# A change to a kernel

A Trainium2 kernel in raw Bass. Each change is traced through the code before it is run; then its result is given, and at the end why.

## The inputs

From the reference program:

~~~python
D_MODEL = 1024
BATCH = 1
SEQ = 1024
DEPTH = 1
CHUNK = 64
Q_BLOCK = 128
DIFF_HEADS = 4
DIFF_DH = 64
DIFF_QK_W = DIFF_HEADS * 2 * DIFF_DH
DIFF_V_W = DIFF_HEADS * 2 * DIFF_DH
GLA_HEADS = 4
GLA_DK = 64
GLA_DV = 128
GLA_QK_W = GLA_HEADS * GLA_DK
GLA_V_W = GLA_HEADS * GLA_DV
GLA_RANK = 16
GLA_GATE_NORM = 16.0
IN_WIDTHS = (DIFF_QK_W, DIFF_QK_W, DIFF_V_W,
             GLA_QK_W, GLA_QK_W, GLA_V_W, GLA_V_W, GLA_RANK,
             D_MODEL, D_MODEL)
IN_WIDTH = sum(IN_WIDTHS)
N_EXPERTS = 32
TOP_K = 4
D_FF = D_MODEL
SWIGLU_LIMIT = 7.0
SWIGLU_ALPHA = 1.702
MOE_BLOCK = 128
N_MOD = 6
EPS = 1e-6
kernel_name = 'hybrid_diffattn_gla_moe_block'
_drawn_inputs = setup_inputs
def setup_inputs(seed: int = 0) -> dict:
    key = jax.random.key(seed)
    ks = jax.random.split(key, 26)
    f32 = jnp.float32
    L, D, E, F = DEPTH, D_MODEL, N_EXPERTS, D_FF
    def nrm(k, shape, scale):
        return jax.random.normal(k, shape, f32) * scale
    return {
        'x': nrm(ks[0], (BATCH, SEQ, D), 1.0),
        'c': nrm(ks[1], (BATCH, D), 1.0),
        'w_ada': nrm(ks[2], (L, D, N_MOD * D), D ** -0.5),
        'b_ada': nrm(ks[3], (L, N_MOD * D), 0.02),
        'norm1_g': 1.0 + nrm(ks[4], (L, D), 0.1),
        'w_in': nrm(ks[5], (L, D, IN_WIDTH), D ** -0.5),
        'lambda_q1': nrm(ks[6], (L, DIFF_DH), 0.1),
        'lambda_k1': nrm(ks[7], (L, DIFF_DH), 0.1),
        'lambda_q2': nrm(ks[8], (L, DIFF_DH), 0.1),
        'lambda_k2': nrm(ks[9], (L, DIFF_DH), 0.1),
        'diff_norm_g': 1.0 + nrm(ks[10], (L, 2 * DIFF_DH), 0.1),
        'w_alpha_up': nrm(ks[11], (L, GLA_RANK, GLA_QK_W), GLA_RANK ** -0.5),
        'b_alpha': nrm(ks[12], (L, GLA_QK_W), 0.1),
        'gla_norm_g': 1.0 + nrm(ks[13], (L, GLA_DV), 0.1),
        'w_branch_diff': nrm(ks[14], (L, DIFF_V_W, D), DIFF_V_W ** -0.5),
        'w_branch_gla': nrm(ks[15], (L, GLA_V_W, D), GLA_V_W ** -0.5),
        'w_out': nrm(ks[16], (L, D, D), D ** -0.5),
        'norm2_g': 1.0 + nrm(ks[17], (L, D), 0.1),
        'w_router': nrm(ks[18], (L, D, E), D ** -0.5),
        'b_router': nrm(ks[19], (L, E), 0.01),
        'w_gate_up': nrm(ks[20], (L, E, D, 2 * F), D ** -0.5),
        'b_gate_up': nrm(ks[21], (L, E, 2 * F), 0.01),
        'w_down': nrm(ks[22], (L, E, F, D), F ** -0.5),
        'b_down': nrm(ks[23], (L, E, D), 0.01),
        'final_norm_g': 1.0 + nrm(ks[24], (D,), 0.1),
    }
def setup_inputs(seed=0):
    import zlib
    import numpy as np
    out = dict(_drawn_inputs(seed))
    spreads = {}
    factors = {'lambda_q1': 125.968,
     'lambda_k2': 142.472,
     'b_gate_up': 8.0,
     'b_down': 8.0,
     'lambda_k1': 5.047}
    for name, (base, spread) in spreads.items():
        noise = np.random.default_rng([zlib.crc32(name.encode()), seed]).standard_normal(out[name].shape)
        drawn = base * np.exp(spread * noise) if base else spread * noise
        out[name] = jnp.asarray(drawn.astype(out[name].dtype))
    for name, factor in factors.items():
        out[name] = (out[name] * factor).astype(out[name].dtype)
    return out
~~~

## The kernel

This version passes the check below. Parts that the changes do not touch are left out, as marked.

~~~python
import math
from contextlib import ExitStack
import concourse.bass as bass
from concourse import mybir
F32 = mybir.dt.float32
F32R = mybir.dt.float32r
I32 = mybir.dt.int32
U32 = mybir.dt.uint32
ALU = mybir.AluOpType
ACT = mybir.ActivationFunctionType
AX = mybir.AxisListType.X
P = 128
D = 1024
# ... lines 14 to 29 left out
N = 512
# ... lines 31 to 42 left out
def wait_apart(eng, sem, value):
    eng.wait_ge(sem, value)
    eng.sem_inc(PASSED[0], 1)
class Count:
    def __init__(self, eng, sem, base=0):
        self.eng, self.sem, self.base, self.n = eng, sem, base, 0
# ... lines 49 to 64 left out
def phase_modulate(nc, m):
    sem, sb = m.sem, m.scoped
# ... lines 67 to 70 left out
    SMALL = C_ROWS + VEC_ROWS + KT + 2
    G_COL = C_ROWS + VEC_ROWS
    with ExitStack() as ctx:
        small = sb(ctx, "small_rows", [SMALL, P], F32)
        cols = sb(ctx, "small_columns", [P, SMALL], F32)
# ... lines 76 to 87 left out
        ps = pv[:, 1, P:P + SMALL]
# ... lines 89 to 140 left out
        def _(act):
# ... lines 142 to 149 left out
            for half in range(2):
                for t in range(half * NT // 2, (half + 1) * NT // 2):
# ... lines 152 to 154 left out
                    act.activation(sq[:], xt[:, t], ACT.Square, accum_out=st[:, 0, t:t + 1]).then_inc(sumsq_done, 1)
# ... lines 156 to 178 left out
        def _(pool):
            pool.memset(m.ident[:], 0.0).then_inc(const_done, 1)
            pool.wait_ge(const_done, 1)
            pool.affine_select(out=m.ident[:], in_=m.ident[:], compare_op=ALU.not_equal, fill=1.0, base=0,
# ... lines 183 to 190 left out
        def _(dve):
            dve.wait_ge(small_turned, 1)
            dve.tensor_copy(cols[:], ps).then_inc(cols_done, 1)
# ... lines 194 to 249 left out
        def _(pe):
# ... lines 251 to 265 left out
            def turn(k):
                if k >= TURNED:
                    pe.wait_ge(kept, k - TURNED + 1)
                for t in range(NT):
                    if k == 0:
                        pe.wait_ge(xn_done, t + 1)
                    ins = pe.transpose(pt[:, k % TURNED, t * P:(t + 1) * P], xt[:, t, k * P:(k + 1) * P], m.ident[:])
# ... lines 273 to 275 left out
            pe.transpose(ps, small[:], m.ident[0:SMALL, 0:SMALL]).then_inc(small_turned, 1)
# ... lines 277 to 288 left out
def load_w_in(m, eng, q, done):
    w = m.w_in[0].rearrange("(k p) n -> p k n", p=P)
    eng.dma_start(m.win_raw[:, q % 2], w[:, :, W_IN_COLUMNS[q]:W_IN_COLUMNS[q] + N]).then_inc(done, 16)
# ... lines 292 to 294 left out
def phase_project(nc, m):
    sem, sb = m.sem, m.scoped
    with ExitStack() as ctx:
# ... lines 298 to 304 left out
        ps = m.psum(ctx, "ps1", [P, 4, N])
# ... lines 306 to 368 left out
        def _(act):
# ... lines 370 to 375 left out
            for q in range(CHUNKS):
                for x in range(UNITS):
# ... lines 378 to 384 left out
                    if q == SWISH:
                        act.activation(outb[:, x % 4], ps[:, x % 4], ACT.Sigmoid).then_inc(sigm, 1)
                    else:
                        if q == SWISH + 1 and x == 0:
                            act.wait_ge(evac, q * UNITS)
                        act.activation(outb[:, x % 4], ps[:, x % 4], ACT.Copy).then_inc(evac, 1)
# ... lines 391 to 394 left out
        def _(dve):
# ... lines 396 to 413 left out
            for q in range(CHUNKS):
                for x in range(UNITS):
# ... lines 416 to 424 left out
                    if q == SWISH:
                        dve.wait_ge(sigm, x + 1)
                        dve.tensor_tensor(outb[:, x % 4], ps[:, x % 4], outb[:, x % 4], ALU.mult).then_inc(evac, 1)
# ... lines 428 to 433 left out
        def _(pe):
# ... lines 435 to 442 left out
            for q in range(CHUNKS):
                b = q % 2
                for x in range(UNITS):
# ... lines 446 to 450 left out
                    for k in range(KT):
# ... lines 452 to 460 left out
                        ins = three(pe, ps[:, x % 4], a, w, k == 0, k == KT - 1)
                    ins.then_inc(unit, 1)
def phase_attention(nc, m):
    sem, sb = m.sem, m.scoped
    G = 4
    with ExitStack() as ctx:
# ... lines 467 to 482 left out
        nrm = sb(ctx, "a_nrm", [P, 3, 2 * NT], F32)
# ... lines 484 to 514 left out
        sumsq = sem("a_sumsq")
# ... lines 516 to 541 left out
        def fill_of(i0, n):
            return AHEAD[i0] + FILLED.index(n)
# ... lines 544 to 554 left out
        def _(sp):
# ... lines 556 to 558 left out
            sp.sem_inc(pv, U)
# ... lines 560 to 602 left out
        def _(pe):
# ... lines 604 to 615 left out
            def turn_of(i0, b, i):
# ... lines 617 to 619 left out
                for c in range(i + 1):
                    ins = pe.transpose(pT[:, c * P:(c + 1) * P], at[:, c * P:(c + 1) * P], m.ident[:])
# ... lines 622 to 652 left out
            def turn_out(i0, g):
                pe.wait_ge(normed, U // G * i0 + g + 1)
                pe.wait_ge(lo, U // G * i0 + g + 1)
                for j in range(G):
                    ins = pe.transpose(pQ[:, j], on[:, g % 2, j], m.ident[:])
                ins.then_inc(turned_o, 1)
            pe.sem_inc(biased, 2)
            pe.sem_inc(kept_done, 1)
            pe.sem_inc(lo, 1)
# ... lines 662 to 694 left out
        def _(dve):
            dve.sem_inc(gate_lo, 1)
# ... lines 697 to 723 left out
            def body(i0):
                v = Count(dve, vec, start + PER * i0)
                def bias_of(b, i):
# ... lines 727 to 730 left out
                    for p in range(2):
                        wait_apart(dve, score, 2 * u + p + 1)
                        dve.tensor_tensor_reduce(out=pr[:, s, p, 0:L], in0=pS[:, p, 0:L], in1=table, scale=1.0, scalar=-3.0e38,
                                                 op0=ALU.add, op1=ALU.max, accum_out=mx[:, s, p:p + 1]).then_inc(biased, 1)
# ... lines 735 to 751 left out
                def norm_of(g):
# ... lines 753 to 755 left out
                    dve.tensor_tensor(on[:, g % 2], kept[:, units], nrm[:, 2, units].unsqueeze(2).to_broadcast([P, G, DV]), ALU.mult).then_inc(normed, 1)
# ... lines 757 to 795 left out
        def _(act):
# ... lines 797 to 815 left out
            act.sem_inc(gate_hi, 1)
            act.sem_inc(aT_done, 1)
            act.sem_inc(turned, 1)
            act.sem_inc(turned_o, 2)
            def body(i0):
                def exp_of(b, i):
# ... lines 822 to 825 left out
                    for p in range(2):
                        act.activation(pr[:, s, p, 0:L], pr[:, s, p, 0:L], ACT.Exp, bias=nb[:, s, p:p + 1], scale=DH ** -0.5,
                                       accum_out=sm[:, s, p:p + 1]).then_inc(exped, 1)
# ... lines 829 to 833 left out
                def square_of(b, i):
                    u = of(b, i) + U * i0
                    act.wait_ge(kept_done, u + 2)
                    act.wait_ge(sumsq, u + 1)
                    act.activation(sq[:], kept[:, of(b, i)], ACT.Square, accum_out=nrm[:, 0, of(b, i):of(b, i) + 1]).then_inc(sumsq, 1)
# ... lines 839 to 867 left out
                act.wait_ge(sumsq, U * i0 + U + 1)
                act.activation(nrm[:, 1], nrm[:, 0], ACT.Ln, scale=1.0 / DV, bias=m.eps[:, 0:1]).then_inc(logd, 1)
                act.wait_ge(logd, i0 + 1)
                act.activation(nrm[:, 2], nrm[:, 1], ACT.Exp, scale=-0.5).then_inc(rstd, 1)
# ... lines 872 to 880 left out
            act.sem_inc(sumsq, 1)
            head_pairs(act, body)
def phase_gla(nc, m):
    sem, sb = m.sem, m.scoped
    HALF = NT // 2
    with ExitStack() as ctx:
# ... lines 887 to 1037 left out
        def _(pe):
# ... lines 1039 to 1051 left out
            def turn(a, b):
                pe.wait_ge(scaled_done, 3 * a + 4)
                for j in range(4):
                    ins = pe.transpose(pT[:, j], qs[:, b, j // 2, (j % 2) * P:(j % 2 + 1) * P], m.ident[:])
# ... lines 1056 to 1078 left out
            def turn_out(t):
# ... lines 1080 to 1082 left out
                for h in range(HEADS):
                    ins = pe.transpose(pQ[t % 2][:].rearrange("p a n -> p (a n)")[:, h * P:(h + 1) * P], on[:, t % 2, h], m.ident[:])
                ins.then_inc(turned_o, 1)
            def branch(q, half, to):
                cols = slice(half * N, (half + 1) * N)
                pe.wait_ge(wa_lo, WEIGHTS_OF.index(q) + 1)
# ... lines 1089 to 1112 left out
            pe.sem_inc(gated, 1)
            pe.sem_inc(exp_done, 1)
# ... lines 1115 to 1131 left out
        def _(act):
# ... lines 1133 to 1153 left out
            def squares(t, b):
                act.wait_ge(delta, 2 * t + 2)
                act.wait_ge(summed, t + 1)
                act.activation(sq[:, b].rearrange("p (b a) n -> p a b n", a=2), pO[:, :, 0:2], ACT.Square).then_inc(squared, 1)
# ... lines 1158 to 1172 left out
            act.sem_inc(summed, 2)
# ... lines 1174 to 1203 left out
        def _(dve):
            dve.memset(att[:], 0.0).then_inc(att_set, 1)
            dve.memset(state[:], 0.0).then_inc(state_done, 2)
            dve.sem_inc(masked, 2)
            dve.sem_inc(scaled_done, 1)
# ... lines 1209 to 1288 left out
def load_branches(m, eng, b, cols, done):
    for j, w in enumerate((m.w_branch_diff, m.w_branch_gla)):
        eng.dma_start(m.wb_raw[:, b, j], w[0].rearrange("(k p) n -> p k n", p=P)[:, :, cols]).then_inc(done, 16)
def phase_merge(nc, m, merged):
    sem, sb = m.sem, m.scoped
    with ExitStack() as ctx:
# ... lines 1295 to 1302 left out
        ps = m.psum(ctx, "ps3", [P, 2, 2, N])
# ... lines 1304 to 1324 left out
        def _(sp):
            sp.sem_inc(lo, 4)
# ... lines 1327 to 1364 left out
        def _(dve):
# ... lines 1366 to 1371 left out
            def rest(n, b):
                q = ORDER[n]
                dve.wait_ge(gate_on, n + 1)
                for half in range(2):
# ... lines 1376 to 1378 left out
                    for j in range(2):
                        of = ps[:, half, j] if j in branches_of(n) else m.early[:, q, cols]
# ... lines 1381 to 1387 left out
        def _(pe):
            pe.sem_inc(scaled, 4)
            for n in range(KT):
                b = n % 2
                pe.wait_ge(wlo, n + 1)
                for half in range(2):
# ... lines 1394 to 1396 left out
                    for j in branches_of(n):
                        oH, oL = ((m.aTH, m.aTL), (m.gTH, m.gTL))[j]
                        for k in range(HEADS):
                            kk = j * HEADS + k
                            ins = three(pe, ps[:, half, j], (wH[:, b, kk], wL[:, b, kk]), (oH[:, k, cols], oL[:, k, cols]), k == 0, k == HEADS - 1)
                    ins.then_inc(unit, 1)
def routing_tiles(m, ctx, name, rank_ps=None):
    r, sb, sem = Memory(), m.scoped, m.sem
# ... lines 1405 to 1416 left out
    r.ps = m.psum(ctx, name + "_ps", [P, 4, P])
# ... lines 1418 to 1486 left out
def keep_weights(dve, v, m, r, t, n):
    high, low, again = (m.wc3[j * NE:(j + 1) * NE, t] for j in range(3))
    dve.wait_ge(r.wc_out, n + 1)
    v.inc(dve.tensor_copy(high, r.ps[0:NE, 1]))
    v.step(dve.tensor_copy(again, r.ps[0:NE, 1]))
    dve.tensor_tensor(low, r.ps[0:NE, 1], high.bitcast(F32), ALU.subtract).then_inc(r.wc_kept, 1)
# ... lines 1493 to 1501 left out
def turn_weights(pe, m, r, t, n):
# ... lines 1503 to 1505 left out
    pe.transpose(r.ps[0:NE, 1], r.wc[:, t % 2], m.ident[:]).then_inc(r.wc_out, 1)
# ... lines 1507 to 1517 left out
def phase_out(nc, m):
    sem, sb = m.sem, m.scoped
    with ExitStack() as ctx:
# ... lines 1521 to 1525 left out
        nrm = sb(ctx, "o_nrm", [P, NT, 4], F32)
# ... lines 1527 to 1534 left out
        ps = m.psum(ctx, "ps4", [P, 2, D])
# ... lines 1536 to 1555 left out
        added = sem("o_added")
        sumsq = sem("o_sumsq")
# ... lines 1558 to 1568 left out
        def _(sp):
            for k in range(KT):
                if k < OUT_AHEAD:
                    sp.sem_inc(raw_in[k], 16)
# ... lines 1573 to 1580 left out
            for t in range(NT):
# ... lines 1582 to 1585 left out
                sp.wait_ge(added, t + 1)
# ... lines 1587 to 1595 left out
        def _(act):
# ... lines 1597 to 1607 left out
            for t in range(NT):
                if t:
                    turned_out(t - 1)
                act.wait_ge(added, t + 1)
                act.activation(sq[:], x2[:, t % 2], ACT.Square, accum_out=nrm[:, t, 0:1]).then_inc(sumsq, 1)
                act.wait_ge(sumsq, t + 1)
                act.activation(nrm[:, t, 1:2], nrm[:, t, 0:1], ACT.Sqrt, scale=1.0 / D, bias=m.eps[:, 0:1]).then_inc(rooted, 1)
# ... lines 1615 to 1639 left out
        def _(dve):
# ... lines 1641 to 1651 left out
            for t in range(NT):
# ... lines 1653 to 1659 left out
                dve.tensor_tensor(x2[:, b], ps[:, b], m.mod[:, 0:D], ALU.mult).then_inc(resid, 1)
                dve.wait_ge(resid, t + 1)
                dve.tensor_tensor(x2[:, b], x2[:, b], xt[:, b], ALU.add).then_inc(added, 1)
# ... lines 1663 to 1666 left out
                dve.reciprocal(nrm[:, t, 2:3], nrm[:, t, 1:2]).then_inc(rstd, 1)
                dve.wait_ge(rstd, t + 1)
                dve.scalar_tensor_tensor(out=h2[:, b], in0=x2[:, b], scalar=nrm[:, t, 2:3], in1=m.mod[:, 2 * D:3 * D], op0=ALU.mult, op1=ALU.mult).then_inc(norm, 1)
# ... lines 1670 to 1681 left out
        def _(pe):
            def product(t):
# ... lines 1684 to 1687 left out
                for half, k in order:
# ... lines 1689 to 1697 left out
                    ins = three(pe, ps[:, t % 2, cols], (m.mTH[:, k, rows], m.mTL[:, k, rows]), (wH[:, k, cols], wL[:, k, cols]), k == 0, k == KT - 1)
# ... lines 1699 to 1702 left out
            def turn_h(t):
# ... lines 1704 to 1708 left out
                for k in range(KT):
                    ins = pe.transpose(pT[:, k * P:(k + 1) * P], h2[:, t % 2, k * P:(k + 1) * P], m.ident[:])
# ... lines 1711 to 1729 left out
def phase_route(nc, m):
    sem, sb = m.sem, m.scoped
    ROWS = MAX_ROUNDS + 2
    PIECES = KT // 2
    with ExitStack() as ctx:
# ... lines 1735 to 1816 left out
        def _(dve):
# ... lines 1818 to 1841 left out
            dve.sem_inc(cum_in, 1)
# ... lines 1843 to 1856 left out
            dve.sem_inc(rows_in, 1)
# ... lines 1858 to 1896 left out
def load_gu(m, sp, e, c, b, half, done):
    k = slice(half * (KT // 2), (half + 1) * (KT // 2))
    src = m.w_gate_up[0][bass.ds(e, 1), c, half].rearrange("a p k g n -> p (a k g n)")
    sp.dma_start(m.gu_raw[:, b, k].rearrange("p k g n -> p (k g n)"), src).then_inc(done, 16)
def load_dn(m, sp, e, c, b, done):
    src = m.w_down[0][bass.ds(e, 1), c].rearrange("a p k n -> p (a k n)")
    sp.dma_start(m.dn_raw[:, b].rearrange("p k n -> p (k n)"), src).then_inc(done, 16)
# ... lines 1904 to 1908 left out
def phase_experts(nc, m):
    sem, sb = m.sem, m.scoped
    KD = FC // P
    QG = 4
    with ExitStack() as ctx:
# ... lines 1914 to 1995 left out
        def _(sp):
# ... lines 1997 to 2002 left out
            def first_sums(r):
# ... lines 2004 to 2006 left out
                for t in range(4):
                    sp.dma_start(ct.y[t], m.y_sum[t * P:(t + 1) * P, :]).then_inc(ct.y_in[t], 16)
# ... lines 2009 to 2011 left out
            def body(r, U, two, final=False):
# ... lines 2013 to 2015 left out
                for c in range(CH):
                    if final and not two and c == CH - 1:
                        first_sums(r)
                    for half in range(2):
# ... lines 2020 to 2022 left out
                        else:
                            sp.sem_inc(gu_in[(c + 1) % 2][half], 16)
# ... lines 2025 to 2027 left out
                    else:
                        sp.sem_inc(dn_in[c % 2], 16)
# ... lines 2030 to 2047 left out
            sp.dma_start(ct.gf, m.final_g.rearrange("(a d) -> a d", a=1).to_broadcast([P, D])).then_inc(ct.gf_in, 16)
            for t in range(4, NT):
                sp.dma_start(ct.y[t], m.y_sum[t * P:(t + 1) * P, :]).then_inc(ct.y_in[t], 16)
# ... lines 2051 to 2057 left out
        def _(pool):
# ... lines 2059 to 2067 left out
            def add_rows(s, part, done):
                pool.indirect_dma_start(out=m.y_sum[:, :], out_offset=bass.IndirectOffsetOnAxis(ap=dest[0:part.stop - part.start, 0, s, 0:1].bitcast(U32), axis=0),
                                        in_=ys[part, s], in_offset=None, compute_op=ALU.add).then_inc(done, 16)
# ... lines 2071 to 2074 left out
            def scatter_halves(blocks, halves):
# ... lines 2076 to 2080 left out
                pool.sem_inc(pair_ready, 16)
            pool.sem_inc(pair_ready, 16)
# ... lines 2083 to 2125 left out
        def _(pe):
            pe.sem_inc(hidden, 2)
            pe.sem_inc(x_half_used, 1)
            pe.sem_inc(dn_done, 2)
            pe.sem_inc(y_out, 2)
            def turn_x(r, i):
# ... lines 2132 to 2135 left out
                for k in range(4):
                    kk = 4 * (i % 2) + k
                    ins = pe.transpose(p_xt[:, k * P:(k + 1) * P], xg[:, 1 - i // 2, kk * P:(kk + 1) * P], m.ident[:])
                ins.then_inc(x_turned, 1)
            def turn_a(n):
                pe.wait_ge(activated, n + 2)
                pe.wait_ge(a_lo_done, n + 1)
                for k in range(KD):
                    ins = pe.transpose(p_at[:, k * P:(k + 1) * P], av[:, k * P:(k + 1) * P], m.ident[:])
# ... lines 2145 to 2163 left out
            for i in range(4):
# ... lines 2165 to 2167 left out
                for k in range(4):
                    kk = 4 * half + k
                    ins = pe.transpose(p_dn[:, s, kk * P:(kk + 1) * P], xg[:, s, kk * P:(kk + 1) * P], m.ident[:])
                ins.then_inc(x_turned, 1)
            def body(r, U, two, first):
# ... lines 2173 to 2175 left out
                for l, c, s, last, (pc, ps) in units(two):
                    n = U + l
                    if c == 1 and not ahead:
                        pe.sem_inc(x_turned, 2)
# ... lines 2180 to 2209 left out
                    if l or not first:
                        down(n - 1, q4 + (pc if l else -1), B + 2, pc, ps)
# ... lines 2212 to 2228 left out
        def _(act):
# ... lines 2230 to 2272 left out
            act.sem_inc(xT_done, 1)
# ... lines 2274 to 2282 left out
            def single(r, U):
                act.sem_inc(xT_done, 2)
                act.sem_inc(low_out, CH)
# ... lines 2286 to 2308 left out
            def body(r, U, two, first):
# ... lines 2310 to 2312 left out
                if not two:
                    act.sem_inc(low_out, CH)
                for l, c, s, last, (pc, ps) in units(two):
# ... lines 2316 to 2334 left out
                    if l and ps:
                        spill(n - 1, (l - 1) % 2)
                    piece()
                    if l:
                        swish(n - 1, (l - 1) % 2, ps)
                        if ps:
                            act.sem_inc(low_out, 1)
                        piece()
                        piece()
                    if l or not first:
                        high_a(n - 1, ps if l else 0)
# ... lines 2346 to 2370 left out
        def _(dve):
# ... lines 2372 to 2384 left out
            def activate(n, parity, s=0):
# ... lines 2386 to 2391 left out
                dve.sem_inc(with_bias, 1)
                dve.wait_ge(up_clamped, n + 3)
                dve.scalar_tensor_tensor(out=av[:], in0=sg[:], scalar=GATE_MAX, in1=gb[:, 1], op0=ALU.min, op1=ALU.mult).then_inc(activated, 1)
            def evacuate(n, s, done, count, kept):
                dve.wait_ge(dn_done, n + 3)
                if done is not None:
                    dve.wait_ge(done, count)
# ... lines 2399 to 2403 left out
                dve.tensor_tensor(x_both[:, :, BOTTOM], xT[:, 1, :, BOTTOM], x_both[:, :, TOP].bitcast(F32), ALU.subtract).then_inc(x1_lo_done, 1)
            def low_x(r, half):
                k = slice(half * (KT // 2), (half + 1) * (KT // 2))
                dve.wait_ge(x_hi_done, 2 * r + half + 1)
                dve.tensor_tensor(x_lo[:, k], xT[:, 0, k], x_hi[:, k].bitcast(F32), ALU.subtract).then_inc(x_lo_done, 1)
            def low_a(n, s=0):
                dve.wait_ge(a_hi_done, n + 1)
                if s:
                    at_ = p_at[:, 0:FC].rearrange("p (k n) -> p k n", n=P)
                    dve.tensor_tensor(a_hi[:, :, BOTTOM], at_[:, :, TOP], a_hi[:, :, TOP].bitcast(F32), ALU.subtract).then_inc(a_lo_done, 1)
                    return
                dve.tensor_tensor(a_lo[:].rearrange("p k n -> p (k n)"), p_at[:, 0:FC], a_hi[:].rearrange("p k n -> p (k n)").bitcast(F32),
                                  ALU.subtract).then_inc(a_lo_done, 1)
            dve.sem_inc(with_bias, 2)
            dve.sem_inc(up_clamped, 2)
            dve.memset(av[:], 0.0).then_inc(activated, 1)
            dve.wait_ge(activated, 1)
            dve.sem_inc(a_lo_done, 1)
            low_x(0, 0)
            low_x(0, 1)
            low_x1(0)
            doubled_from = dve.value_load(m.rounds[0:1, 5:6], min_val=0, max_val=16)
            def single(r, U):
                for c in range(CH):
                    n = U + c
                    gu_count, dn_count = 16 * r + QG * (c + 1), 8 * r + KD * c
                    if c:
                        activate(n - 1, (c - 1) % 2)
                    for j in range(QG - 1):
                        gu_piece(gu_count + j, c + 1, j)
                        if c == 1 and j == 1:
                            evacuate(n - 2, 0, scattered, 16 * r, 2 * r)
                    for j in range(KD):
                        dn_piece(dn_count + j, c, j)
                    if c == CH - 1:
                        low_x(r + 1, 0)
                    low_a(n - 1)
                    gu_piece(gu_count + QG - 1, c + 1, QG - 1)
                activate(U + CH - 1, (CH - 1) % 2)
                low_x(r + 1, 1)
            def body(r, U, two, first):
                if not (two or first):
                    return single(r, U)
                for l, c, s, last, (pc, ps) in units(two):
                    n = U + l
                    if not two:
                        todo = [("g", 0), ("g", 1), ("g", 2), ("g", 3), ("d", 0), ("d", 1)]
                    elif s == 1:
                        todo = [("g", 0), ("d", 0), ("d", 1)]
                    else:
                        todo = [("g", 1), ("g", 2), ("g", 3)]
                    def piece():
                        if todo:
                            kind, j = todo.pop(0)
                            if kind == "d":
                                dn_piece(8 * r + KD * c + j, c, j)
                            else:
                                gu_piece(16 * r + QG * (c + 1) + j, c + 1, j)
                    if l and ps:
                        with_low(n - 1, (l - 1) % 2)
                    piece()
                    if l:
                        activate(n - 1, (l - 1) % 2, ps)
                        piece()
                    if l or not first:
                        low_a(n - 1, ps if l else 0)
                    if (c, s) == ((CH - 1, 0) if two else (CH - 2, 0)):
                        low_x1(r + 1)
                    if (c, s) == (CH - 1, 0):
                        low_x(r + 1, 0)
                        activate(n, l % 2)
                        low_x(r + 1, 1)
                    if l == 1 and not first:
                        evacuate(n - 2, 0, scattered, 16 * r, 2 * r)
                    while todo:
                        piece()
                if two:
                    evacuate(n - 1, 1, None if first else pair_ready, 0 if first else dve.snap(16 * r + doubled_from), 2 * r + 2)
            total, n = rounds(dve, body)
            low_a(total - 1)
# ... lines 2484 to 2489 stand in the diff
    gu1 = m.raw_at + HALF_GU
    dn0, dn1 = m.raw_at + 2 * HALF_GU, m.raw_at + 2 * HALF_GU + HALF_DN
    def over(name, shape, dt, at):
        return nc.alloc_sbuf_tensor_at(name, shape, dt, offset=at)
    y_early = over("c_y_early", [P, 4, D], F32, gu1)
    y_late = over("c_y_late", [P, 4, D], F32, m.gu_hi_at)
    k.y = [y_early[:, t] for t in range(4)] + [y_late[:, t] for t in range(4)]
    k.bd = over("c_bias_rows", [3 * NE, D], F32, dn0)[:]
    k.gf = m.final_g_rows[:]
    k.bd3 = over("c_bias_parts", [3 * NE, D], F32R, dn0 + 4 * D)[:]
    k.hot = over("c_token_rows", [P, NT, P], F32R, dn1)
    k.y_hi = over("c_y_hi", [P, D], F32R, m.gu_hi_at + HALF_GU)
    k.y_lo = over("c_y_lo", [P, D], F32R, m.gu_hi_at + HALF_GU + 4 * D)
    k.placei = m.scoped(ctx, "c_place", [P, P], I32)
    k.place = k.placei[:].bitcast(F32)
    k.to = m.scoped(ctx, "c_to", [P, 1], F32)
    k.nrm = m.scoped(ctx, "c_nrm", [P, NT, 4], F32)
    k.last = ys[:, 0]
    k.junk = junk[:, 0].rearrange("p k n -> p (k n)")
    k.ps = [p_gu[:].rearrange("p b g n -> p (b g n)"), p_dn[:, 1], p_dn[:, 0]]
    k.y_in = [sem(f"c_y_in{i}") for i in range(NT)]
    k.bd_in = sem("c_bd_in")
    k.gf_in = sem("c_gf_in")
    k.pooled = sem("c_pooled")
    k.hot_done = sem("c_hot_done")
    k.to_done = sem("c_to_done")
    k.bd_done = sem("c_bd_done")
    k.last_half = sem("c_last_half")
    k.last_gated = sem("c_last_gated")
    k.last_hi = sem("c_last_hi")
# ... lines 2520 to 2525 stand in the diff
    k.done = sem("c_done")
    k.out_done = sem("c_out_done")
    return k
def combine_sync(sp, m, k):
    for t in range(NT):
        sp.wait_ge(k.done, t + 1)
        sp.dma_start(m.out[0, t * P:(t + 1) * P, :], k.y[t]).then_inc(k.out_done, 16)
    sp.wait_ge(k.out_done, 16 * NT)
def combine_pool(pool, m, k):
    c = Count(pool, k.pooled)
    c.step(pool.iota(k.placei[:], [[1, P]], base=0, channel_multiplier=0))
    pool.tensor_copy(k.place, k.placei[:]).then_inc(k.pooled, 1)
def combine_tensor(pe, m, k):
    def bias(t):
        pe.wait_ge(k.bd_done, 1)
# ... lines 2541 to 2550 stand in the diff
            cols = slice(half * N, (half + 1) * N)
            pe.wait_ge(k.last_hi, half + 1)
            pe.matmul(k.ps[t % 3][:, cols], k.hot[:, t], k.y_hi[:, cols], start=False, stop=False)
            pe.wait_ge(k.last_lo, half + 1)
            ins = pe.matmul(k.ps[t % 3][:, cols], k.hot[:, t], k.y_lo[:, cols], start=False, stop=True)
        ins.then_inc(k.added, 1)
    for t in range(2):
        bias(t)
    for t in range(2):
        last_block(t)
    for t in range(2, NT):
        bias(t)
        last_block(t)
def combine_scalar(act, m, k):
    act.wait_ge(k.bd_in, 16)
    act.activation(k.bd3, k.bd, ACT.Copy).then_inc(k.bd_done, 1)
    for half in range(2):
        cols = slice(half * N, (half + 1) * N)
# ... lines 2569 to 2576 stand in the diff
    weight = dest[:, 1:2].bitcast(F32)
    def last_gate(half):
        cols = slice(half * N, (half + 1) * N)
        dve.wait_ge(k.last_half, half + 1)
        dve.scalar_tensor_tensor(out=k.last[:, cols], in0=k.ps[2][:, cols], scalar=weight, in1=m.gate2[:, cols], op0=ALU.mult, op1=ALU.mult).then_inc(k.last_gated, 1)
    def last_low(half):
        cols = slice(half * N, (half + 1) * N)
        dve.wait_ge(k.last_hi, half + 1)
        dve.tensor_tensor(k.y_lo[:, cols], k.last[:, cols], k.y_hi[:, cols].bitcast(F32), ALU.subtract).then_inc(k.last_lo, 1)
    def add(t):
# ... lines 2587 to 2599 stand in the diff
    for t in range(NT):
        dve.tensor_scalar(k.hot[:, t], k.place, float(t * P), k.to[:, 0:1], ALU.add, ALU.is_equal).then_inc(k.hot_done, 1)
    last_gate(0)
    last_gate(1)
# ... lines 2604 to 2610 stand in the diff
def build(nc, x, c, w_ada, b_ada, norm1_g, w_in, lambda_q1, lambda_k1, lambda_q2, lambda_k2, diff_norm_g, w_alpha_up, b_alpha,
          gla_norm_g, w_branch_diff, w_branch_gla, w_out, norm2_g, w_router, b_router, w_gate_up, b_gate_up, w_down, b_down,
          final_norm_g, out):
    with ExitStack() as ctx:
        m = Memory()
        m.x, m.c_, m.w_ada, m.b_ada, m.norm1_g, m.w_in = x, c, w_ada, b_ada, norm1_g, w_in
        m.lambda_q1, m.lambda_k1, m.lambda_q2, m.lambda_k2 = lambda_q1, lambda_k1, lambda_q2, lambda_k2
        m.diff_norm_g, m.w_alpha_up, m.b_alpha, m.gla_norm_g = diff_norm_g, w_alpha_up, b_alpha, gla_norm_g
        m.w_branch_diff, m.w_branch_gla, m.w_out, m.norm2_g = w_branch_diff, w_branch_gla, w_out, norm2_g
        m.w_router, m.b_router, m.w_gate_up, m.b_gate_up = w_router, b_router, w_gate_up, b_gate_up
        m.w_down, m.b_down, m.final_g, m.out = w_down, b_down, final_norm_g, out
        def dram(name, shape, dt=F32):
            return nc.dram_tensor(name, shape, dt, kind="Internal").ap()
        m.by_token = dram("proj_by_token", [4, SEQ, N])
        m.qkT = dram("qk_transposed", [2, N, SEQ])
        m.gatesT = dram("gates_transposed", [4, N, SEQ])
        m.lrT = dram("low_rank_transposed", [RANK + 1, SEQ])
        m.h2 = dram("ffn_input", [SEQ, D])
        m.lists = dram("expert_lists", [NE * LIST + P, LIST_WORDS], I32)
        m.y_sum = dram("expert_sum", [SEQ + P, D])
        m.bias_parts = dram("down_bias_parts", [3 * NE, D])
        PASSED[:] = [nc.alloc_semaphore("passed")]
        phase_sems = []
        def sem(name):
            phase_sems.append(nc.alloc_semaphore(name))
            return phase_sems[-1]
        def end_phase():
            nc.clear_and_free_semaphores(phase_sems)
            phase_sems.clear()
            nc.all_engine_barrier()
        m.sem = sem
        m.scoped = lambda c, name, shape, dt: c.enter_context(nc.sbuf_tensor(name, shape, dt))
        m.psum = lambda c, name, shape: c.enter_context(nc.psum_tensor(name, shape, F32))
        sb = lambda name, shape, dt: m.scoped(ctx, name, shape, dt)
        m.gate2 = sb("gate2", [P, D], F32)
        m.ident = sb("ident", [P, P], F32)
        m.eps = sb("eps", [P, 1], F32)
        m.cols = sb("norm_cols", [P, 2], F32)
        m.csil = sb("silu_c", [P, KT], F32)
        m.wc3 = sb("weights_transposed", [3 * NE, NT, P], F32R)
        m.table = sb("rounds", [1, MAX_ROUNDS + 2, 4], I32)
        m.rounds = sb("round_count", [1, 6], I32)
        vectors = ExitStack()
        m.mod = m.scoped(vectors, "mod", [P, 3 * D], F32)
        with ExitStack() as merged:
            with ExitStack() as scope:
                with ExitStack() as normed:
                    m.hTH = m.scoped(normed, "hT_hi", [P, KT, SEQ], F32R)
                    m.hTL = m.scoped(normed, "hT_lo", [P, KT, SEQ], F32R)
                    with ExitStack() as first:
                        at = next_offset(nc)
                        m.wg_raw = nc.alloc_sbuf_tensor_at("wg_raw", [P, KT, P], F32, offset=at)
                        m.wg_hi = nc.alloc_sbuf_tensor_at("wg_hi", [P, 2, KT, P], F32R, offset=at + KT * P * 4)
                        m.wg_lo = nc.alloc_sbuf_tensor_at("wg_lo", [P, 2, KT, P], F32R, offset=at + 3 * KT * P * 4)
                        m.win_raw = m.scoped(first, "win_raw", [P, 2, KT, N], F32)
                        phase_modulate(nc, m)
                        end_phase()
                        phase_project(nc, m)
                        end_phase()
                    scope.enter_context(nc.sbuf_tensor("right_pad", [P, 24], F32, side="right"))
                    m.aTH = scope.enter_context(nc.sbuf_tensor("aT_hi", [P, HEADS, SEQ], F32R, side="right"))
                    m.aTL = scope.enter_context(nc.sbuf_tensor("aT_lo", [P, HEADS, SEQ], F32R, side="right"))
                    phase_attention(nc, m)
                    end_phase()
                m.gTH = scope.enter_context(nc.sbuf_tensor("gT_hi", [P, HEADS, SEQ], F32R, side="right"))
                m.gTL = scope.enter_context(nc.sbuf_tensor("gT_lo", [P, HEADS, SEQ], F32R, side="right"))
                ahead = ExitStack()
                m.wb_raw = ahead.enter_context(nc.sbuf_tensor("wb_raw", [P, 2, 2, HEADS, P], F32, side="right"))
                phase_gla(nc, m)
                end_phase()
                m.mTH = m.scoped(merged, "mergedT_hi", [P, KT, SEQ], F32R)
                m.wo_ahead = m.scoped(merged, "wo_ahead", [P, OUT_AHEAD, D], F32)
                phase_merge(nc, m, merged)
                end_phase()
                ahead.close()
            routing = ExitStack()
            def right(name, shape, dt):
                return routing.enter_context(nc.sbuf_tensor(name, shape, dt, side="right"))
            m.logits = right("logits", [P, NT, NE], F32)
            m.entry = right("list_entries", [P, TOPK, NT, LIST_WORDS], I32)
# ... lines 2691 to 2747 left out
~~~

## The check

Each version is built for the chip and then run in the instruction-level simulator with its race detector on. The run must end, and the outputs must be finite and agree with the reference within bounds. A version can fail by a data race, a semaphore race, a deadlock, NaN or inf, wrong values, a read of memory that it has not written, or a refusal by the build. The simulator fills memory that was never written with NaN and refuses most reads of bytes that still belong to an earlier tile.

## Change 1, to the kernel above

~~~diff
--- before.py
+++ after.py
@@ -2484,6 +2484,8 @@
             dve.wait_ge(scattered, 16 * n)
             dve.wait_ge(dest_kept, 2 * n)
             combine_vector(dve, m, ct, dest[:, 0, 0])
+SUMMED_BY_PE = (0, 3, 6)
+FREED = (1, 0, 2, 4, 3, 5, 7, 6)
 def combine_tiles(nc, m, ctx, p_gu, p_dn, junk, ys):
     k, sem = Memory(), m.sem
     HALF_GU, HALF_DN = KT * 2 * FC * 4, FC // P * D * 4
@@ -2520,6 +2522,7 @@
     k.last_lo = sem("c_last_lo")
     k.added = sem("c_added")
     k.x3 = sem("c_x3")
+    k.free = sem("c_free")
     k.sumsq = sem("c_sumsq")
     k.rooted = sem("c_rooted")
     k.rstd = sem("c_rstd")
@@ -2541,10 +2544,15 @@
         if t == 2:
             pe.wait_ge(k.last_gated, 2)
         if t >= 3:
-            pe.wait_ge(k.x3, t - 2)
+            pe.wait_ge(k.free, FREED.index(t - 3) + 1)
         for half in range(2):
             cols = slice(half * N, (half + 1) * N)
             pe.matmul(k.ps[t % 3][:, cols], m.wc3[:, t], k.bd3[:, cols], start=True, stop=False)
+        if t in SUMMED_BY_PE:
+            pe.wait_ge(k.y_in[t], 16)
+            for half in range(2):
+                cols = slice(half * N, (half + 1) * N)
+                pe.matmul(k.ps[t % 3][:, cols], m.ident[:], k.y[t][:, cols], start=False, stop=False)
     def last_block(t):
         pe.wait_ge(k.hot_done, t + 1)
         for half in range(2):
@@ -2569,8 +2577,12 @@
         act.wait_ge(k.last_gated, half + 1)
         act.activation(k.y_hi[:, cols], k.last[:, cols], ACT.Copy).then_inc(k.last_hi, 1)
     for t in range(NT):
-        act.wait_ge(k.x3, t + 1)
-        act.activation(k.junk, k.y[t], ACT.Square, accum_out=k.nrm[:, t, 0:1]).then_inc(k.sumsq, 1)
+        if t in SUMMED_BY_PE:
+            act.wait_ge(k.added, t + 1)
+            act.activation(k.junk, k.ps[t % 3], ACT.Square, accum_out=k.nrm[:, t, 0:1]).then_inc(k.sumsq, 1)
+        else:
+            act.wait_ge(k.x3, t + 1 - len([x for x in SUMMED_BY_PE if x < t]))
+            act.activation(k.junk, k.y[t], ACT.Square, accum_out=k.nrm[:, t, 0:1]).then_inc(k.sumsq, 1)
         act.wait_ge(k.sumsq, t + 1)
         act.activation(k.nrm[:, t, 1:2], k.nrm[:, t, 0:1], ACT.Sqrt, scale=1.0 / D, bias=m.eps[:, 0:1]).then_inc(k.rooted, 1)
 def combine_vector(dve, m, k, dest):
@@ -2587,13 +2599,19 @@
         dve.wait_ge(k.y_in[t], 16)
         dve.wait_ge(k.added, t + 1)
         dve.tensor_tensor(k.y[t], k.y[t], k.ps[t % 3], ALU.add).then_inc(k.x3, 1)
+        dve.wait_ge(k.x3, t + 1 - len([x for x in SUMMED_BY_PE if x < t]))
+        dve.sem_inc(k.free, 1)
     def scale(t):
         dve.wait_ge(k.rooted, t + 1)
         dve.reciprocal(k.nrm[:, t, 2:3], k.nrm[:, t, 1:2]).then_inc(k.rstd, 1)
         dve.wait_ge(k.rstd, t + 1)
         if t == 0:
             dve.wait_ge(k.gf_in, 16)
-        dve.scalar_tensor_tensor(out=k.y[t], in0=k.y[t], scalar=k.nrm[:, t, 2:3], in1=k.gf, op0=ALU.mult, op1=ALU.mult).then_inc(k.done, 1)
+        x3 = k.ps[t % 3] if t in SUMMED_BY_PE else k.y[t]
+        dve.scalar_tensor_tensor(out=k.y[t], in0=x3, scalar=k.nrm[:, t, 2:3], in1=k.gf, op0=ALU.mult, op1=ALU.mult).then_inc(k.done, 1)
+        if t in SUMMED_BY_PE:
+            dve.wait_ge(k.done, t + 1)
+            dve.sem_inc(k.free, 1)
     dve.wait_ge(k.pooled, 2)
     dve.tensor_copy(k.to[:], dest[:, 0:1]).then_inc(k.to_done, 1)
     dve.wait_ge(k.to_done, 1)
@@ -2604,7 +2622,8 @@
     last_low(0)
     last_low(1)
     for t in range(NT):
-        add(t)
+        if t not in SUMMED_BY_PE:
+            add(t)
         if t:
             scale(t - 1)
     scale(NT - 1)
~~~

### Trace

1. The hunks, in order.
- Two module constants: `SUMMED_BY_PE = (0, 3, 6)` and `FREED = (1, 0, 2, 4, 3, 5, 7, 6)`.
- One new semaphore, `k.free`.
- `bias(t)`: for t >= 3 the wait moves from `k.x3` to `k.free`. For tiles 0, 3 and 6 there is a wait on `k.y_in[t]` and two matmuls of `m.ident` with `k.y[t]` into `k.ps[t % 3]`, which is always `k.ps[0]`.
- `combine_scalar`: Square reads `k.ps[t % 3]` after `k.added` for those tiles. The others wait for a renumbered `k.x3`.
- `add`: adds a wait on `k.x3` and `dve.sem_inc(k.free, 1)`.
- `scale`: in0 comes from PSUM for the three tiles, followed by a wait on `k.done` and an increment of `k.free`.
- The DVE loop skips `add` for 0, 3 and 6.

2. Does `FREED` match the order in which DVE raises `k.free`? Run the loop:
- t=0: nothing.
- t=1: `add(1)` gives free=1 (tile 1), `scale(0)` gives free=2 (tile 0).
- t=2: `add(2)` gives 3, `scale(1)` gives none.
- t=3: only `scale(2)`.
- t=4: `add(4)` gives 4, `scale(3)` gives 5.
- t=5: `add(5)` gives 6.
- t=6: `scale(5)`.
- t=7: `add(7)` gives 7, `scale(6)` gives 8.

The order is 1, 0, 2, 4, 3, 5, 7, 6, equal to the constant. All increments come from the DVE queue, each behind a wait of its own, so no value has two possible sources.

3. PE waits, `FREED.index(t - 3) + 1`: bias(3) waits for 2, bias(4) for 1, bias(5) for 3, bias(6) for 5, bias(7) for 4. Each value is the one at which the previous tile of the same `k.ps` slot is freed: 0, 1, 2, 3, 4.

4. `k.x3` numbering. Increments come from adds 1, 2, 4, 5, 7, giving 1 to 5. The formula `t + 1 - len([x for x in SUMMED_BY_PE if x < t])` gives t=1: 2-1=1; t=2: 3-1=2; t=4: 5-2=3; t=5: 6-2=4; t=7: 8-3=5. The ACT waits and the DVE waits use the same numbers, and each is exact.

5. Is slot `k.ps[0]` overwritten while tile 0 is still read? The readers are ACT Square after `act.wait_ge(k.added, 1)`, then DVE `scale(0)` with `in0=x3` in PSUM. `scale(0)` first waits `k.rooted` >= 1. The ACT Sqrt behind `rooted` waited for `sumsq` >= 1, so the Square has completed. DVE then waits `k.done` >= 1, the completion of its own PSUM read, and only then raises free to 2. Bias(3) starts behind that. ACT and DVE reads of these banks are also apart, through `rooted`, so the PSUM collision rule of the Trainium skill (two engines on one bank and quadrant) is not met.

6. Tile 3 to tile 6: ACT waits `added` >= 4, `scale(3)` waits `rooted` >= 4, and `dve.wait_ge(k.done, 4)` precedes free=5, which bias(6) needs. Tile 6 has no successor. For DVE-summed tiles, `add(1)` is followed by `dve.wait_ge(k.x3, 1)` before free=1, so bias(4) cannot run over the read of `k.ps[1]`. Tile 2 in `k.ps[2]` keeps its `k.last_gated` wait, and bias(5) waits for 3.

7. Does a cycle arise, with PE now waiting on `scale` as well? PE runs bias 0, bias 1, last_block 0, last_block 1 (added=2), bias 2, last_block 2 (added=3), bias 3 on free=2. DVE: `add(1)` needs added=2, and `scale(0)` needs rooted=1, which needs added=1. Both are met before bias(3).
Middle: bias(6) needs `scale(3)`, which sits behind `add(4)` (added=5) and needs ACT t=3 (added=4). PE has issued last_block(5) by then. ACT must also pass t=1 and t=2, on x3=1 and x3=2, raised by adds earlier in DVE's order.
Last: bias(7) needs free=4. Then `add(7)` has added=8, and `scale(6)` has rooted=7 from ACT on added=7. `scale(7)` needs x3=5 from `add(7)`. No cycle closes.

8. Can the early `pe.wait_ge(k.y_in[0], 16)` stall the loads it waits for? The loads are SP DMAs from `m.y_sum` into `k.y`. In the printed code none waits for `k.added`, `k.free` or anything made by `combine_tensor`. The evacuations and scatters that feed `y_sum` belong to the experts' loop, before this function, and `last_half` is not raised inside it. SP's conditions on lines 2004 and 2031 to 2046 are left out and no fault can rest on them. bias(6) takes a late tile, loaded by the `range(4, NT)` loop with its own semaphore.

9. Order on `k.y[t]`. DMA writes it, PE reads it behind `y_in[t]`. DVE overwrites it in `scale(t)` without its own `y_in` wait. The chain is DMA, `y_in`, PE matmul, the last tile matmul's `added`, ACT, `rooted`, DVE. The Trainium skill states that matmuls complete in program order, so `added` covers the earlier ident matmuls. The output DMA still waits `k.done` >= t+1.

10. Accumulation flags. Each half of a slot is 512 fp32, one bank. The bias matmul has `start=True` per half, then the ident matmul with `start=False`, then hi and lo with `start=False`. No other start falls in those banks meanwhile, since bias(1) goes to `k.ps[1]`. The sum is bias + y + last block, the same three terms `add` had formed.

11. Operands. `m.ident` and `k.y[t]` are both F32, 128 by 128 against 128 by 512, so the pair does not mix F32 with F32R. PSUM holds fp32 for both. Could the contraction over partitions spread a NaN by 0 times NaN? Each `k.y[t]` holds 128 real token rows, all of which had to be finite in the output already. `m.ident` lives in the outer `ctx`, has zeros and a diagonal of 1.0, and is used by the PE transposes in the experts phase.

12. `scale` has one PSUM tensor input, with `k.gf` and the scalar in SBUF, legal under the rule of at most one PSUM tensor. ACT Square reads two adjacent banks into `k.junk` at the same 1024 elements as before. One more semaphore is small, although the phase total cannot be formed from the printed lines.

13. At the phase end: the last raise of `k.free` to 8 comes before `scale(7)` in DVE order, whose `done` SP waits for. No raise of `k.free` is left over behind that.

14. Weighing: the counts, slot reuse and progress all close. The riskiest access is DVE's PSUM read in `scale` against the next bias matmul of slot 0, closed by `dve.wait_ge(k.done, t + 1)` before `dve.sem_inc(k.free, 1)`. A smaller risk is a builder objection to fp32 matmuls inside a group begun with F32R, on which the Trainium skill does not say. The forecast is a pass.

Verdict before the run: it passes the check (chance of passing: 87 in 100).

### Result

The version passed the check.

## Why change 1 passed

A near version failed with a data race:

~~~text
PsumBankConflict: PSUM bank conflict (core 0): PE WRITE(e_pgu) and the earlier Activation READ(e_pgu) both use PSUM bank 0, partitions 0-31, and nothing orders them: the earlier instruction is Activation instruction #2166 and engine PE is only synchronized with Activation instructions through #2165.
Prior Instruction I-11817 : ACT Activation wait:S[c_added]>=1 out=[dt.float32@e_xT_set:[[2048, 128], [1, 1024]], dt.float32@c_nrm_set:[[32, 128], [1, 1]]] in=[dt.float32@e_pgu_set:[[1024, 128], [1, 1024]], 0, 1, 0] func=ActivationFunctionType.Square  update:S[c_sumsq]++1
[cut]
~~~

From that version to this one:

~~~diff
--- before.py
+++ after.py
@@ -2486,4 +2486,5 @@
             combine_vector(dve, m, ct, dest[:, 0, 0])
 SUMMED_BY_PE = (0, 3, 6)
+FREED = (1, 0, 2, 4, 3, 5, 7, 6)
 def combine_tiles(nc, m, ctx, p_gu, p_dn, junk, ys):
     k, sem = Memory(), m.sem
@@ -2544,5 +2545,5 @@
             pe.wait_ge(k.last_gated, 2)
         if t >= 3:
-            pe.wait_ge(k.free, t - 2)
+            pe.wait_ge(k.free, FREED.index(t - 3) + 1)
         for half in range(2):
             cols = slice(half * N, (half + 1) * N)
~~~

Tiles 0, 3 and 6 are now read in PSUM, in `k.ps[0]`, by ACT's Square and later by DVE in `scale`. They are therefore freed late, while `add` frees tiles 1, 2, 4, 5 and 7 earlier. DVE raises `k.free` in the order 1, 0, 2, 4, 3, 5, 7, 6.

`pe.wait_ge(k.free, FREED.index(t - 3) + 1)` turns that order into counts: 2, 1, 3, 5, 4 for `bias(3)` to `bias(7)`. `bias(3)` waits for 2, which DVE raises in `scale(0)` after `k.rooted` >= 1 (Square and Sqrt completed) and `dve.wait_ge(k.done, t + 1)`.

The near version waited for `t - 2`. For `bias(3)` that is 1, which `add(1)` alone supplies, and nothing in `add(1)` follows ACT's Square of tile 0. The message shows exactly that reader: an Activation Square with `wait:S[c_added]>=1`, in `e_pgu`, bank 0, against a PE write. The cut message does not name the PE instruction; the first bias matmul of `bias(3)` is likely. By the same count `bias(6)` would have waited for 4, one below tile 3's 5 (not run).

The deciding rule, that two engines on one bank and quadrant must be ordered, comes from the message and from the Trainium skill's PSUM page, which agree.

The trace in hindsight. The forecast was right. Steps 2 and 3 decided it: they recount the order of `k.free` and the waits 2, 1, 3, 5, 4, and steps 5 and 6 tie them to the Square and to `scale`. Step 8 leaves SP's conditions open because lines are left out; step 12 could not form the semaphore total; step 11's finite rows are an inference. The pass settles, for the checker, the loads' progress, the semaphore space, and step 14's doubt about F32 matmuls in a group begun with F32R. It does not settle the loads' progress for the chip.

To carry over. When tiles that share PSUM slots come to be freed at different points of a loop, list the order in which the freeing semaphore is raised and check that each reuse waits for the count of its own slot's previous tile, with every engine's read completed before that count.
